# A change to a kernel

A Trainium2 kernel in raw Bass. Each change is traced through the code before it is run; then its result is given, and at the end why.

## The inputs

From the reference program:

~~~python
D_MODEL = 1024
BATCH = 1
SEQ = 512
DEPTH = 1
D_MIX = D_MODEL
M_HEADS = 4
M_HEAD_DIM = 128
D_MLSTM = M_HEADS * M_HEAD_DIM
D_GMLP = D_MIX - D_MLSTM
G_GROUPS = 4
G_DIM = D_GMLP // G_GROUPS
CHUNK = 128
CONV_K = 4
N_EXPERTS = 32
TOP_K = 4
D_FF = D_MODEL
SWIGLU_LIMIT = 7.0
SWIGLU_ALPHA = 1.702
MOE_BLOCK = 128
EPS = 1e-6
PROJ_SIZES = (D_MLSTM, D_MLSTM, D_MLSTM, D_MLSTM, M_HEADS, M_HEADS, D_GMLP, D_GMLP)
D_PROJ = sum(PROJ_SIZES)
kernel_name = "hybrid_mlstm_gmlp_moe"
_drawn_inputs = setup_inputs
def setup_inputs(seed: int = 0) -> dict:
    key = jax.random.key(seed)
    ks = jax.random.split(key, 24)
    nrm = lambda k, shape, s: jax.random.normal(k, shape, jnp.float32) * s
    L = DEPTH
    return {
        "x": nrm(ks[0], (BATCH, SEQ, D_MODEL), 1.0),
        "norm1_gain": 1.0 + nrm(ks[1], (L, D_MODEL), 0.05),
        "w_in": nrm(ks[2], (L, D_MODEL, D_PROJ), D_MODEL ** -0.5),
        "conv_qk": nrm(ks[3], (L, CONV_K, 2 * D_MLSTM), CONV_K ** -0.5),
        "b_igate": nrm(ks[4], (L, M_HEADS), 0.1),
        "b_fgate": jnp.linspace(3.0, 6.0, M_HEADS, dtype=jnp.float32)[None] + nrm(ks[5], (L, M_HEADS), 0.1),
        "mlstm_norm_gain": 1.0 + nrm(ks[6], (L, M_HEADS, M_HEAD_DIM), 0.05),
        "gmlp_ln_gain": 1.0 + nrm(ks[7], (L, D_GMLP), 0.05),
        "w_spatial": nrm(ks[8], (L, G_GROUPS, CHUNK, CHUNK), CHUNK ** -0.5),
        "b_spatial": 1.0 + nrm(ks[9], (L, G_GROUPS, CHUNK), 0.1),
        "gmlp_out_gain": 1.0 + nrm(ks[10], (L, D_GMLP), 0.05),
        "w_out": nrm(ks[11], (L, D_MIX, D_MODEL), D_MIX ** -0.5),
        "norm2_gain": 1.0 + nrm(ks[12], (L, D_MODEL), 0.05),
        "w_router": nrm(ks[13], (L, D_MODEL, N_EXPERTS), D_MODEL ** -0.5),
        "b_router": nrm(ks[14], (L, N_EXPERTS), 0.01),
        "w_up": nrm(ks[15], (L, N_EXPERTS, D_MODEL, 2 * D_FF), D_MODEL ** -0.5),
        "b_up": nrm(ks[16], (L, N_EXPERTS, 2 * D_FF), 0.02),
        "w_down": nrm(ks[17], (L, N_EXPERTS, D_FF, D_MODEL), D_FF ** -0.5),
        "b_down": nrm(ks[18], (L, N_EXPERTS, D_MODEL), 0.02),
        "final_gain": 1.0 + nrm(ks[19], (D_MODEL,), 0.05),
    }
def setup_inputs(seed=0):
    import zlib
    import numpy as np
    out = dict(_drawn_inputs(seed))
    spreads = {}
    factors = {'b_igate': 64.0, 'b_up': 6.246, 'b_down': 7.218}
    for name, (base, spread) in spreads.items():
        noise = np.random.default_rng([zlib.crc32(name.encode()), seed]).standard_normal(out[name].shape)
        drawn = base * np.exp(spread * noise) if base else spread * noise
        out[name] = __import__('jax').numpy.asarray(drawn.astype(out[name].dtype))
    for name, factor in factors.items():
        out[name] = (out[name] * factor).astype(out[name].dtype)
    return out
~~~

## The kernel

This version passes the check below. Parts that the changes do not touch are left out, as marked.

~~~python
import concourse.bass as bass
from concourse import mybir
from contextlib import ExitStack
f32 = mybir.dt.float32
f16 = mybir.dt.float16
i32 = mybir.dt.int32
u32 = mybir.dt.uint32
ALU = mybir.AluOpType
ACT = mybir.ActivationFunctionType
AXX = mybir.AxisListType.X
P = 128
T = 512
D = 1024
NT = T // P
NK = D // P
H = 4
HD = 128
DH = H * HD
NE = 32
TOPK = 4
BT = 32
# ... lines 22 to 29 left out
def hybrid_layer(nc, x, norm1_gain, w_in, conv_qk, b_igate, b_fgate, mlstm_norm_gain, gmlp_ln_gain,
# ... lines 31 to 33 left out
    with ctx:
        def sb(name, shape, dt=f32):
            return ctx.enter_context(nc.sbuf_tensor(name, shape, dt))
        def sem(name):
            return ctx.enter_context(nc.semaphore(name))
        def sems(name, n):
            return [sem(f"{name}{i}") for i in range(n)]
# ... lines 41 to 46 stand in the diff
        PIECE = 4096
        def up(par):
            return W[par][:, 0:2 * UPH].rearrange("p (k g h c) -> p k g h c", k=NK, g=2, h=2)
        def down(par):
            return W[par][:, 2 * UPH:3 * UPH].rearrange("p (k n) -> p k n", k=NK)
        ident = sb("ident", [P, P])
        n2g = sb("n2g", [P, NK])
# ... lines 54 to 75 left out
        vaug = m(NT * H * 129).rearrange("p (c h d) -> p c h d", c=NT, h=H)
        wspT = m(DH)
        lng = m(DH)
        tri, maskneg = m(P), m(P)
        rowsT = m(60)
        bg = m(8)
        gf = m(32).rearrange("p (c n) -> p c n", c=NT)
        gtmp = m(16).rearrange("p (c h) -> p c h", c=NT)
        lf = m(16)
        rtok = m(16)
        tq = m(64).rearrange("p (q c h) -> p q c h", q=4, c=NT)
        st = m(64)
        R = W[1]
        xnT = R[:, 0:4096].rearrange("p (k t) -> p k t", k=NK)
        HT = R[:, 0:2048].rearrange("p (b k t) -> p b k t", b=2, k=NK)
        HS = R[:, 2048:4096].rearrange("p (b n) -> p b n", b=2)
        qkpre = R[:, 4096:8216].rearrange("p (f t) -> p f t", f=8)
        WT = R[:, 4096:6144].rearrange("p (c n) -> p c n", c=NT)
        kw = R[:, 6144:7680].rearrange("p (c n) -> p c n", c=3)
        logits = misc[:, 1024:1152].rearrange("p (c n) -> p c n", c=NT)
        qkT = R[:, 8216:12312].rearrange("p (f t) -> p f t", f=8)
        osig = R[:, 12312:14360].rearrange("p (c n) -> p c n", c=NT)
        sigtmp = R[:, 12312:13336].rearrange("p (b n) -> p b n", b=2)
        ug = R[:, 14360:16408].rearrange("p (c n) -> p c n", c=NT)
        vg = R[:, 16408:18456].rearrange("p (c n) -> p c n", c=NT)
        G = R[:, 18456:24576]
        xin = G[:, 0:4096].rearrange("p (c n) -> p c n", c=NT)
# ... lines 103 to 107 left out
        AT = G[:, 0:1024].rearrange("p (b n) -> p b n", b=2)
# ... lines 109 to 111 left out
        negM = G[0:H, 4620:5132].rearrange("p (c t) -> p c t", c=NT)
        wr = R[:, 15384:15640].rearrange("p (k n) -> p k n", k=NK)
        rb = R[:, 15640:15672]
        wg = R[:, 13336:13592].rearrange("p (k n) -> p k n", k=NK)
# ... lines 116 to 122 stand in the diff
        S = W[0][:, 2 * UPH:3 * UPH]
        xres = S[:, 0:4096].rearrange("p (c n) -> p c n", c=NT)
        hcat = S[:, 4096:8192].rearrange("p (c n) -> p c n", c=NT)
        vsqj = G[:, 2056:2568]
# ... lines 127 to 132 stand in the diff
        off[0] = 8216
        def r(n):
            off[0] += n
            return R[:, off[0] - n:off[0]]
# ... lines 137 to 147 left out
        G16 = r(768).bitcast(f16).rearrange("p (a g) -> p a g", a=16)
# ... lines 149 to 155 stand in the diff
        tokm = r(16)
        part_i = r(4).bitcast(i32)
# ... lines 158 to 164 stand in the diff
        bbs = r(36)
        expb = r(128)
        late = r(4)
        before, heavier, turnb, turn = r(36), r(32), r(32), r(4)
# ... lines 169 to 173 left out
        iota16 = r(48).bitcast(f16)
        lo16, hi16 = r(8).bitcast(f16), r(8).bitcast(f16)
        tok_s, gate_s = r(48).bitcast(f16)[0:BT, :], r(96)[0:BT, :]
        spread16 = r(64).bitcast(f16)[0:BT, :].rearrange("p (j t) -> p j t", j=H)
        spread = r(128)[0:BT, :].rearrange("p (j t) -> p j t", j=H)
# ... lines 179 to 186 left out
        B = [ctx.enter_context(nc.psum_tensor(f"B{i}", [P, 512], f32)) for i in range(8)]
        s_tile = sems("s_tile", NT)
        s_place, s_atp, s_order = sem("s_place"), sem("s_atp"), sem("s_order")
        s_gb, s_gtab, s_small_tab, s_spread, s_g32 = (sem("s_gb"), sem("s_gtab"), sem("s_small_tab"), sem("s_spread"),
                                                      sem("s_g32"))
# ... lines 192 to 200 stand in the diff
        s_proj, s_pev = sem("s_proj"), sem("s_pev")
        s_conv, s_sig, s_qk = sem("s_conv"), sem("s_sig"), sem("s_qk")
        s_vnm, s_vsq, s_vh = sem("s_vnm"), sem("s_vsq"), sem("s_vh")
        s_wspT, s_wspe, s_wspm = sem("s_wspT"), sem("s_wspe"), sem("s_wspm")
        s_sp, s_hg, s_hsq, s_hgr = sem("s_sp"), sem("s_hg"), sem("s_hsq"), sem("s_hgr")
        s_nm, s_s, s_k = sem("s_nm"), sem("s_s"), sem("s_k")
        s_at, s_e, s_wt, s_kw = sem("s_at"), sem("s_e"), sem("s_wt"), sem("s_kw")
        s_p, s_nd = sem("s_p"), sem("s_nd")
# ... lines 209 to 211 left out
        s_nT, s_nTe, s_lg, s_lge = sem("s_nT"), sem("s_nTe"), sem("s_lg"), sem("s_lge")
        s_rowst = sems("s_rowst", 2)
        s_trash = sem("s_trash")
        s_rc, s_v8, s_ex = sem("s_rc"), sem("s_v8"), sem("s_ex")
# ... lines 216 to 233 left out
        s_xr, s_vr, s_hsr, s_lr, s_hr = sem("s_xr"), sem("s_vr"), sem("s_hsr"), sem("s_lr"), sem("s_hr")
# ... lines 235 to 237 left out
            def link(ins):
                n[0] += 1
                ins.then_inc(ch[name], 1)
                eng.wait_ge(ch[name], n[0])
            return link
        def wcols(c0):
            return w_in[0, :, c0:c0 + 512].rearrange("(k p) n -> p k n", p=P)
# ... lines 245 to 252 left out
        def load_bias_up(eng, par, e):
            src = b_up[0, e].rearrange("e (a j c) -> (e j) a c", j=H, c=128)
            eng.dma_start(bias_up[par][0:P:BT, :].rearrange("p (a c) -> p a c", c=128), src).then_inc(s_bu[par], 16)
        def load_bias_dn(eng, par, e):
            src = b_down[0, e].rearrange("e (j c) -> (e j) c", j=H)
            eng.dma_start(bias_dn[par][0:P:BT, :], src).then_inc(s_bd[par], 16)
        block = ctx.enter_context(nc.Block())
        @block.sync
        def _(sp):
            def load_x(c):
                sp.dma_start(xin[:, c, :], x[0, P * c:P * (c + 1), :]).then_inc(s_tile[c], 16)
# ... lines 264 to 278 stand in the diff
                         yzero.unsqueeze(1).broadcast_to([P, T * TOPK * H * 2 // P, 128])).then_inc(s_yclear, 16)
            sp.wait_ge(s_proj, 24)
# ... lines 281 to 356 left out
        def _(pool):
# ... lines 358 to 360 left out
            pool.affine_select(out=ident[:], in_=ident[:], compare_op=ALU.not_equal, fill=1.0, base=0,
                               pattern=[[-1, P]], channel_multiplier=1).then_inc(s_const, 1)
            pool.memset(wg, 0.0).then_inc(s_const, 1)
            pool.memset(yzero, 0.0).then_inc(s_const, 1)
            link(pool.memset(tri, 1.0))
            pool.affine_select(out=tri, in_=tri, compare_op=ALU.is_ge, fill=0.0, base=0,
                               pattern=[[1, P]], channel_multiplier=-1).then_inc(s_const, 1)
# ... lines 368 to 376 stand in the diff
            for c in range(NT):
                pool.wait_ge(s_xsq, c + 1)
                rstd(st[:, c:c + 1], D, s_xr)
            pool.wait_ge(s_wspe, 1)
            pool.affine_select(out=wspT.rearrange("p (g t) -> p g t", g=H), in_=wspT.rearrange("p (g t) -> p g t", g=H),
                               compare_op=ALU.is_ge, fill=0.0, base=0,
                               pattern=[[0, H], [1, P]], channel_multiplier=-1).then_inc(s_wspm, 1)
# ... lines 384 to 399 left out
            pool.iota(iota_i, pattern=[[1, NBMAX]], base=0, channel_multiplier=0).then_inc(s_rc, 1)
            pool.iota(tokm_i, pattern=[[TOPK * P, NT], [1, TOPK]], base=-TOPK * T, channel_multiplier=TOPK)\
                .then_inc(s_rc, 1)
            pool.iota(part_i[:, 0:1], pattern=[[0, 1]], base=0, channel_multiplier=1).then_inc(s_rc, 1)
            pool.memset(ones, 1.0).then_inc(s_rc, 1)
            pool.memset(ones16, 1.0).then_inc(s_rc, 1)
            pool.memset(zrow, 0.0).then_inc(s_rc, 1)
            link(pool.memset(stri, 1.0))
# ... lines 408 to 417 stand in the diff
                rstd(st[:, 40 + c:41 + c], D, s_hr)
# ... lines 419 to 481 left out
        def _(act):
            link = chained(act, "act")
            rows = rows_src
            for r0, n, src in ((0, 8, norm1_gain[0].rearrange("(k p) -> k p", p=P)), (8, 4, mlstm_norm_gain[0]),
# ... lines 486 to 492 stand in the diff
                               accum_out=st[:, c:c + 1]).then_inc(s_xsq, 1)
# ... lines 494 to 531 stand in the diff
            squares = [None]
            def squares_vg(c):
                act.wait_ge(s_vnm, c + 1)
                after_squares()
                act.activation(vsqj, vg[:, c, :], ACT.Square, bias=st[:, 12 + c:13 + c],
                               accum_out=st[:, 16 + c:17 + c]).then_inc(s_vsq, 1)
                squares[0] = (s_vsq, c + 1)
            def squares_gating(c):
                act.wait_ge(s_hg, c + 1)
                after_squares()
                act.activation(vsqj, hcat[:, c, DH:D], ACT.Square, accum_out=st[:, 20 + c:21 + c]).then_inc(s_hsq, 1)
# ... lines 543 to 591 left out
            with act.Fori(0, total) as g:
                act.wait_ge(m_gl, g + 1)
                act.activation(sg, z[:, 0:256], ACT.Sigmoid, scale=ALPHA).then_inc(m_sg, 1)
            for c in range(NT):
# ... lines 596 to 598 left out
                act.activation(sqf, hfin[:, c, :], ACT.Square, accum_out=st_f[:, c:c + 1]).then_inc(f_sq, 1)
        @block.vector
        def _(dve):
            link = chained(dve, "dve")
# ... lines 603 to 618 stand in the diff
                    V.tensor_tensor(xnT[:, 4 * hf:4 * hf + 4, P * c:P * (c + 1)],
                                    B[6 + hf][:].rearrange("p (k t) -> p k t", k=4),
# ... lines 621 to 639 stand in the diff
                        ins = V.tensor_scalar(qkT[:, f, :], qkpre[:, f, 0:T], w, None, ALU.mult)
                    else:
                        ins = V.scalar_tensor_tensor(qkT[:, f, :], qkpre[:, f, j:j + T], w, qkT[:, f, :],
                                                     ALU.mult, ALU.add)
                    if j < 3:
                        link(ins)
                ins.then_inc(s_conv, 1)
            def silu(f):
# ... lines 648 to 655 stand in the diff
                V.memset(Q, 0.0)
                dve.wait_ge(s_rbT, 1)
                V.tensor_copy(bT, B[4][0:H, :].rearrange("p (c t) -> p c t", c=NT))
                link(V.tensor_copy(cm[0][:, :, 64:192], rT))
                a, d = 0, 1
                while d < P:
# ... lines 662 to 667 stand in the diff
                mpb = mp[:, 0:NT].unsqueeze(2).broadcast_to([H, NT, P])
                Mlb = Ml[:, :].unsqueeze(2).broadcast_to([H, NT, P])
                link(V.tensor_tensor(negM, cm[a][:, :, 64:192], mpb, ALU.max))
                link(V.tensor_scalar(negM, negM, -1.0, None, ALU.mult))
                Qq = [Q[32 * q:32 * q + H, :].rearrange("p (c t) -> p c t", c=NT) for q in range(4)]
                V.tensor_tensor(Qq[0], negM, mpb, ALU.add)
# ... lines 674 to 697 stand in the diff
                link(V.tensor_scalar(vg[:, c, :], vg[:, c, :], st[:, 12 + c:13 + c], st[:, 16 + c:17 + c],
                                     ALU.add, ALU.mult))
# ... lines 700 to 706 stand in the diff
                ins.then_inc(s_hg, 1)
            def gating_norm(c):
                dve.wait_ge(s_hsr, c + 1)
# ... lines 710 to 720 stand in the diff
                dve.wait_ge(s_e, c + 1)
                dve.wait_ge(s_s, c + 1)
                V.tensor_tensor(WT[:, c, :], AT[:, c % 2, :], B[3][:], ALU.mult).then_inc(s_wt, 1)
            def numerators(c):
                if c >= 1:
# ... lines 726 to 732 stand in the diff
                    else:
# ... lines 734 to 737 left out
                        V.tensor_tensor(ND[:, h, :], ND[:, h, :], b[:, 0:129], ALU.add).then_inc(s_nd, 1)
                dve.wait_ge(s_nd, H * (c + 1))
# ... lines 740 to 784 left out
            def norm_evac(c):
                for hf in range(2):
                    dve.wait_ge(s_nT, 2 * c + hf + 1)
                    V.tensor_tensor(hnT[:, c % 2, 4 * hf:4 * hf + 4, :], B[4 + hf][:].rearrange("p (k t) -> p k t", k=4),
# ... lines 789 to 799 stand in the diff
                link(V.max_index(i8[:, c, :], v8[:, c, :], logits[:, c, :]))
                link(V.tensor_copy(idxf[:, c, :], i8[:, c, 0:TOPK]))
                link(V.tensor_tensor(OH[:, c], iota_f[:, 0:NE].unsqueeze(1).broadcast_to([P, TOPK, NE]),
                                     idxf[:, c, :].unsqueeze(2).broadcast_to([P, TOPK, NE]), ALU.is_equal))
                link(V.tensor_reduce(Mk[:, c, :], OH[:, c].rearrange("p k e -> p e k"), AXX, ALU.add))
                V.tensor_copy(Mk16[:, c, :], Mk[:, c, :]).then_inc(s_mk, 1)
# ... lines 806 to 824 left out
            for step, c in ((heads, 0), (vg_mean, 0), (heads_gate, 0), (heads, 1), (heads_gate, 1), (vg_norm, 0),
                            (heads, 2), (vg_mean, 1), (heads_gate, 2), (heads, 3), (vg_norm, 1), (heads_gate, 3),
                            (vg_mean, 2), (gating, 0), (vg_norm, 2), (gating, 1), (gating_norm, 0), (vg_mean, 3),
# ... lines 828 to 840 stand in the diff
                    for j in range(H):
                        q = slice(BT * j, BT * (j + 1))
# ... lines 843 to 850 left out
                if c == NT - 1:
# ... lines 852 to 873 stand in the diff
            dve.wait_ge(s_cnt, 2)
            link(V.scalar_tensor_tensor(rk[:, 3:4], ranks[:, 3:4, 0], 1.0, Mk[:, 3:4, 0], ALU.add, ALU.mult))
            V.tensor_scalar(pick[0][:, 3, :], lanes, rk[:, 3:4], st[:, 43:44], ALU.is_equal, ALU.mult).then_inc(s_pick, 1)
# ... lines 877 to 881 left out
            V.tensor_scalar(nbb[0:NE, P:P + NE], ones[0:NE, 0:NE], late[0:NE, 0:1], None, ALU.mult).then_inc(s_ranked, 1)
# ... lines 883 to 1030 left out
            def add_residual(c):
                dve.wait_ge(s_tile[c], 32)
# ... lines 1033 to 1036 left out
                    .then_inc(f_y, 1)
# ... lines 1038 to 1044 stand in the diff
                final_norm(c)
        @block.tensor
        def _(pe):
# ... lines 1048 to 1054 stand in the diff
                ins.then_inc(s_proj, 1)
# ... lines 1056 to 1065 stand in the diff
                    for k in range(4):
                        ins = nc.tensor.transpose(B[6 + hf][:, P * k:P * (k + 1)],
# ... lines 1068 to 1095 stand in the diff
                    for c in range(NT):
                        mm(B[5][0:H, P * c:P * (c + 1)], rtok[:, H * c:H * (c + 1)], ident[:], start=True, stop=True)
                        ins = mm(B[4][0:H, P * c:P * (c + 1)], lf[:, H * c:H * (c + 1)], tri, start=True, stop=True)
                    ins.then_inc(s_rbT, 1)
                if f == 6:
                    pe.wait_ge(s_q, 1)
                    picks = ident[:].rearrange("p (q n) -> p q n", q=4)[:, :, 0:H]
# ... lines 1103 to 1109 stand in the diff
            def spatial(c):
                pe.wait_ge(s_vh, c + 1)
                pe.wait_ge(*((s_hg, c) if c >= 1 else (s_wspm, 1)))
                for g in range(H):
                    ins = mm(B[7][:, P * g:P * (g + 1)], wspT[:, P * g:P * (g + 1)], vg[:, c, P * g:P * (g + 1)],
                             start=True, stop=True)
# ... lines 1116 to 1126 stand in the diff
                    ins = mm(B[3][:, P * h:P * (h + 1)], qkT[:, H + h, t], qkT[:, h, t], start=True, stop=True)
                ins.then_inc(s_s, 1)
                if c < NT - 1:
                    pe.wait_ge(*((s_kw, H * c) if c >= 1 else (s_wspe, 1)))
# ... lines 1131 to 1133 left out
            def chunk_heads(c):
                pe.wait_ge(s_wt, c + 1)
                if c < NT - 1:
# ... lines 1137 to 1145 stand in the diff
                    if c < NT - 1:
# ... lines 1147 to 1152 stand in the diff
                    pe.wait_ge(s_hTe, 2 * c)
# ... lines 1154 to 1158 left out
            def rank_of(c):
                for d in range(c + 1):
                    ins = mm(B[2][:, NE * c:NE * (c + 1)], stri16 if d == c else ones16, Mk16[:, d, :],
# ... lines 1162 to 1168 stand in the diff
                ins.then_inc(s_cnt, 1)
            def project_out(c):
                pe.wait_ge(s_hTe, 2 * c + 2)
                for n in range(2):
# ... lines 1173 to 1178 stand in the diff
                            ranks_early()
# ... lines 1180 to 1188 stand in the diff
                    pe.wait_ge(s_n2row, 64)
                for hf in range(2):
                    pe.wait_ge(s_h, 2 * c + hf + 1)
                    for k in range(4):
# ... lines 1193 to 1205 stand in the diff
                    pe.wait_ge(s_qk, 8)
                chunk_products(c)
            for c in range(NT):
# ... lines 1209 to 1216 left out
                elif c == 2:
# ... lines 1218 to 1228 stand in the diff
                    for j in range(H):
                        ins = mm(B[3][BT * j:BT * (j + 1), QC * n:QC * (n + 1)]
# ... lines 1231 to 1360 left out
~~~

## The check

Each version is built for the chip and then run in the instruction-level simulator with its race detector on. The run must end, and the outputs must be finite and agree with the reference within bounds. A version can fail by a data race, a semaphore race, a deadlock, NaN or inf, wrong values, a read of memory that it has not written, or a refusal by the build. The simulator fills memory that was never written with NaN and refuses most reads of bytes that still belong to an earlier tile.

## Change 1, to the kernel above

~~~diff
--- before.py
+++ after.py
@@ -41,6 +41,7 @@
         hres = nc.dram_tensor("hres", (NROW, QC), f32, kind="Internal").ap()
         hsrow = nc.dram_tensor("hsrow", (NROW, QC), f32, kind="Internal").ap()
         yrow = nc.dram_tensor("yrow", (YROW, QC), f32, kind="Internal").ap()
+        nmrow = nc.dram_tensor("nmrow", (H, T), f32, kind="Internal").ap()
         WSZ = 24576
         W = [sb("W0", [P, WSZ]), sb("W1", [P, WSZ])]
         UPH = NK * 2 * 512
@@ -116,7 +117,7 @@
         gpart = R[:, 16408:16920]
         fold4 = G[:, 5424:5432]
         yzero = G[:, 5480:5608]
-        sel = G[0:H, 5608:6120].rearrange("p (h t) -> p h t", h=H)
+        NM = G[:, 2568:4616].rearrange("p (h c t) -> p h c t", h=H, c=NT)
         grp = [W[0][:, 4096 * i:4096 * (i + 1)].rearrange("p (k n) -> p k n", k=NK) for i in range(6)]
         VG, VGG, QG, KG, UG, OG = range(6)
         wo = W[0][:, UPH:2 * UPH].rearrange("p (k n) -> p k n", k=NK)
@@ -127,6 +128,7 @@
         sq1k = misc[:, 0:1024]
         wsp_src = ug[:, 0, :].rearrange("p (g s) -> p g s", g=H)
         rows_src = ug[0:60, 1, 0:P]
+        rspread = ug[:, 2, :]
         yfin = W[0][:, 0:16384].rearrange("p (c n) -> p c n", c=NT)
         hfin = W[0][:, 16384:20480].rearrange("p (c n) -> p c n", c=NT)
         grow, sqf, st_f = W[0][:, 20480:21504], W[0][:, 21504:22528], W[0][:, 22528:22532]
@@ -149,7 +151,7 @@
         Ug = r(512).rearrange("p (a t) -> p a t", a=16)
         hnT = R[:, tabs0:tabs0 + 2048].rearrange("p (b k t) -> p b k t", b=2, k=NK)
         Mk = r(128).rearrange("p (c e) -> p c e", c=NT)
-        pos = r(128).rearrange("p (c e) -> p c e", c=NT)
+        strips, fold32 = r(128), r(NE)
         iota_i = r(96).bitcast(i32)
         iota_f = r(96)
         tokm_i = r(16).bitcast(i32)
@@ -158,7 +160,6 @@
         partf = r(4)
         ones = r(128)
         stri = r(128)
-        tre = r(36)
         cnt = r(8)
         cnt_i = cnt.bitcast(i32)
         nbb = r(128 + NE)
@@ -192,9 +193,9 @@
         s_rows, s_wg, s_small, s_late = sem("s_rows"), sem("s_wg"), sem("s_small"), sem("s_late")
         s_grp = sems("s_grp", 6)
         s_wo, s_xres = sem("s_wo"), sem("s_xres")
-        s_const, s_gpart, s_gparte = sem("s_const"), sem("s_gpart"), sem("s_gparte")
-        s_xsq, s_xs, s_xT, s_xTe = sem("s_xsq"), sem("s_xs"), sem("s_xT"), sem("s_xTe")
-        s_rT, s_rTe = sem("s_rT"), sem("s_rTe")
+        s_const, s_strip, s_stripe = sem("s_const"), sem("s_strip"), sem("s_stripe")
+        s_xsq, s_qev, s_xT, s_xTe = sem("s_xsq"), sem("s_qev"), sem("s_xT"), sem("s_xTe")
+        s_rT, s_vg2 = sem("s_rT"), sem("s_vg2")
         s_gates, s_gneg, s_gln, s_lf = sem("s_gates"), sem("s_gneg"), sem("s_gln"), sem("s_lf")
         s_btok, s_rtok, s_rbT, s_q, s_tq, s_tqe = (sem("s_btok"), sem("s_rtok"), sem("s_rbT"), sem("s_q"),
                                                   sem("s_tq"), sem("s_tqe"))
@@ -264,15 +265,20 @@
             def load_group(slot, c0):
                 sp.dma_start(grp[slot], wcols(c0)).then_inc(s_grp[slot], 16)
             load_x(0)
-            load_x(1)
-            load_group(VG, 1024)
-            load_x(2)
-            load_x(3)
+            sp.dma_start(grp[VG][:, 0:4, :], wcols(1024)[:, 0:4, :]).then_inc(s_grp[VG], 16)
+            sp.dma_start(grp[VG][:, 4:8, :], wcols(1024)[:, 4:8, :]).then_inc(s_vg2, 16)
+            for c in range(1, NT):
+                load_x(c)
             load_group(QG, 0)
-            sp.wait_ge(s_const, 6)
+            sp.wait_ge(s_const, 5)
             sp.dma_start(wg[:, :, 0:8], w_in[0, :, 2048:2056].rearrange("(k p) n -> p k n", p=P)).then_inc(s_wg, 16)
             for slot, c0 in ((KG, 512), (OG, 1536), (VGG, 2568), (UG, 2056)):
                 load_group(slot, c0)
+            sp.wait_ge(s_q, 1)
+            sp.dma_start(nmrow.rearrange("h (c t) -> h c t", c=NT), negM).then_inc(s_nm, 16)
+            sp.wait_ge(s_nm, 16)
+            sp.dma_start(NM.rearrange("p h c t -> p (h c t)"),
+                         nmrow.rearrange("(a h) t -> a (h t)", a=1).broadcast_to([P, H * T])).then_inc(s_nm, 16)
             sp.wait_ge(s_proj, 12)
             sp.dma_start(wo, w_out[0].rearrange("(k p) n -> p k n", p=P)).then_inc(s_wo, 16)
             sp.dma_start(yrow[0:T * TOPK * H, :].rearrange("(p r) (a n) -> p (r a) n", p=P, n=128),
@@ -368,9 +374,6 @@
             link(pool.memset(maskneg, 0.0))
             pool.affine_select(out=maskneg, in_=maskneg, compare_op=ALU.is_ge, fill=-BIG, base=0,
                                pattern=[[1, P]], channel_multiplier=-1).then_inc(s_const, 1)
-            link(pool.memset(sel, 0.0))
-            pool.affine_select(out=sel, in_=sel, compare_op=ALU.not_equal, fill=1.0, base=0,
-                               pattern=[[-1, H], [0, P]], channel_multiplier=1).then_inc(s_const, 1)
             def rstd(col, n, done):
                 link(pool.tensor_scalar(col, col, 1.0 / n, EPS, ALU.mult, ALU.add))
                 pool.tensor_tensor(col, col, half[:, 0:col.shape[1]], ALU.pow).then_inc(done, 1)
@@ -408,10 +411,7 @@
             link(pool.affine_select(out=stri, in_=stri, compare_op=ALU.is_gt, fill=0.0, base=0,
                                     pattern=[[1, P]], channel_multiplier=-1))
             pool.tensor_copy(stri16, stri).then_inc(s_rc, 1)
-            link(pool.memset(tre, 1.0))
-            pool.affine_select(out=tre, in_=tre, compare_op=ALU.is_gt, fill=0.0, base=0,
-                               pattern=[[1, 36]], channel_multiplier=-1).then_inc(s_rc, 1)
-            pool.wait_ge(s_rc, 8)
+            pool.wait_ge(s_rc, 7)
             pool.dma_start(hsrow[T * H:NROW, :], zrow).then_inc(s_trash, 16)
             for c in range(NT):
                 pool.wait_ge(s_h2, c + 1)
@@ -486,7 +486,7 @@
                                (12, 4, gmlp_out_gain[0].rearrange("(k p) -> k p", p=P)),
                                (16, 8, norm2_gain[0].rearrange("(k p) -> k p", p=P)),
                                (24, 32, conv_qk[0].rearrange("j (f p) -> (j f) p", p=P)), (56, 4, b_spatial[0])):
-                act.dma_start(rows[r0:r0 + n, :], src).then_inc(s_rows, 16)
+                act.dma_start(rows[r0:r0 + n, :], src).then_inc(s_rows if r0 == 0 else s_small, 16)
             for c in range(NT):
                 act.wait_ge(s_tile[c], 16)
                 act.activation(qkT[:, 2 * c:2 * c + 2, :], xin[:, c, :].rearrange("p (a n) -> p a n", a=2), ACT.Square,
@@ -494,38 +494,31 @@
             act.dma_start(bg[:, 0:4], b_igate.broadcast_to([P, H])).then_inc(s_gb, 16)
             act.dma_start(bg[:, 4:8], b_fgate.broadcast_to([P, H])).then_inc(s_gb, 16)
             act.dma_start(lng, gmlp_ln_gain.broadcast_to([P, DH])).then_inc(s_small, 16)
-            act.dma_start(wsp_src, w_spatial[0].rearrange("g t s -> t g s")).then_inc(s_late, 16)
+            act.dma_start(wsp_src, w_spatial[0].rearrange("g t s -> t g s")).then_inc(s_small, 16)
             for c in range(NT):
                 act.wait_ge(s_proj, 1 + c)
-                act.activation(vaug[:, c, :, 0:HD], B[c % 2][:].rearrange("p (h d) -> p h d", h=H), ACT.Copy)\
-                    .then_inc(s_pev, 1)
-            for n in range(8):
-                act.wait_ge(s_proj, n + 5)
-                act.activation(qkpre[:, n, 3:515], B[n % 2][:], ACT.Copy).then_inc(s_pev, 1)
-                if n == 0:
-                    act.wait_ge(s_gneg, 1)
-                    link(act.activation(gtmp, gtmp, ACT.Exp))
-                    act.activation(gtmp, gtmp, ACT.Ln, bias=1.0).then_inc(s_gln, 1)
-                if n >= 1:
-                    f = n - 1
-                    act.wait_ge(s_conv, f + 1)
-                    if f >= 2:
-                        act.wait_ge(s_qk, f - 1)
-                    act.activation(sigtmp[:, f % 2, :], qkT[:, f, :], ACT.Sigmoid).then_inc(s_sig, 1)
-            act.wait_ge(s_conv, 8)
-            act.wait_ge(s_qk, 6)
-            act.activation(sigtmp[:, 1, :], qkT[:, 7, :], ACT.Sigmoid).then_inc(s_sig, 1)
+                act.wait_ge(s_xr, c + 1)
+                act.activation(vaug[:, c, :, 0:HD], B[c % 2][:].rearrange("p (h d) -> p h d", h=H), ACT.Copy,
+                               scale=st[:, c:c + 1]).then_inc(s_pev, 1)
+            act.wait_ge(s_gneg, 1)
+            link(act.activation(gtmp, gtmp, ACT.Exp))
+            act.activation(gtmp, gtmp, ACT.Ln, bias=1.0).then_inc(s_gln, 1)
+            for f in range(8):
+                act.wait_ge(s_conv, f + 1)
+                if f >= 2:
+                    act.wait_ge(s_qk, f - 1)
+                act.activation(sigtmp[:, f % 2, :], qkT[:, f, :], ACT.Sigmoid).then_inc(s_sig, 1)
             act.wait_ge(s_qk, 8)
             def sigmoid_o(c):
                 act.wait_ge(s_proj, 13 + c)
-                act.activation(osig[:, c, :], B[c % 2][:], ACT.Sigmoid).then_inc(s_pev, 1)
+                act.activation(osig[:, c, :], B[c % 2][:], ACT.Sigmoid, scale=st[:, c:c + 1]).then_inc(s_pev, 1)
             def gelu_vg(c):
                 act.wait_ge(s_proj, 17 + 2 * c)
-                act.activation(vg[:, c, :], B[0][:], ACT.Gelu_apprx_tanh, accum_out=st[:, 8 + c:9 + c])\
-                    .then_inc(s_pev, 1)
+                act.activation(vg[:, c, :], B[0][:], ACT.Gelu_apprx_tanh, scale=st[:, c:c + 1],
+                               accum_out=st[:, 8 + c:9 + c]).then_inc(s_pev, 1)
             def gelu_u(c):
                 act.wait_ge(s_proj, 18 + 2 * c)
-                act.activation(ug[:, c, :], B[1][:], ACT.Gelu_apprx_tanh).then_inc(s_pev, 1)
+                act.activation(ug[:, c, :], B[1][:], ACT.Gelu_apprx_tanh, scale=st[:, c:c + 1]).then_inc(s_pev, 1)
             def after_squares():
                 if squares[0]:
                     act.wait_ge(*squares[0])
@@ -603,16 +596,9 @@
             V = nc.vector
             V.memset(qkpre[:, :, 0:3], 0.0)
             link(V.memset(vaug[:, :, :, HD:HD + 1], 1.0))
-            def x_norm(c):
-                dve.wait_ge(s_xr, c + 1)
-                V.tensor_scalar(xin[:, c, :], xin[:, c, :], st[:, c:c + 1], None, ALU.mult).then_inc(s_xs, 1)
-            for c in range(NT):
-                x_norm(c)
-                if c == 0:
-                    dve.wait_ge(s_rT, 1)
-                    V.tensor_copy(rowsT, B[5][:, 0:60]).then_inc(s_rTe, 1)
-                    dve.wait_ge(s_rTe, 1)
-                    V.tensor_copy(n2g[:], rowsT[:, 16:24])
+            dve.wait_ge(s_rT, 1)
+            link(V.tensor_copy(rowsT[:, 0:8], B[5][:, 0:8]))
+            for c in range(NT):
                 for hf in range(2):
                     i = 2 * c + hf
                     dve.wait_ge(s_xT, i + 1)
@@ -621,19 +607,29 @@
                                     rowsT[:, 4 * hf:4 * hf + 4].unsqueeze(2).broadcast_to([P, 4, P]), ALU.mult)\
                         .then_inc(s_xTe, 1)
             V.tensor_reduce(fold4, ident[:].rearrange("p (a n) -> p n a", a=4)[:, 0:8, :], AXX, ALU.add)
-            dve.wait_ge(s_gpart, 1)
-            V.tensor_copy(gpart, B[4][:]).then_inc(s_gparte, 1)
+            dve.wait_ge(s_strip, 1)
+            V.tensor_copy(gpart, B[4][:]).then_inc(s_stripe, 1)
+            dve.wait_ge(s_rT, 2)
+            link(V.tensor_copy(rowsT[:, 8:60], B[3][:, 8:60]))
+            V.tensor_copy(n2g[:], rowsT[:, 16:24])
+            dve.wait_ge(s_rT, 3)
+            link(V.tensor_copy(rspread, B[2][:]))
             dve.wait_ge(s_gates, 1)
             dve.wait_ge(s_gb, 32)
-            link(V.tensor_tensor(gf, B[5][:, 0:32].rearrange("p (c n) -> p c n", c=NT),
-                                 bg.unsqueeze(1).broadcast_to([P, NT, 8]), ALU.add))
+            dve.wait_ge(s_xr, NT)
+            for c in range(NT):
+                link(V.scalar_tensor_tensor(gf[:, c, :], B[5][:, 8 * c:8 * (c + 1)], st[:, c:c + 1], bg,
+                                            ALU.mult, ALU.add))
             link(V.tensor_scalar(gtmp, gf[:, :, 4:8], -1.0, None, ALU.mult))
             V.tensor_tensor(gtmp, gtmp, gf[:, :, 4:8], ALU.min).then_inc(s_gneg, 1)
             dve.wait_ge(s_gln, 1)
             V.scalar_tensor_tensor(lf.rearrange("p (c h) -> p c h", c=NT), gf[:, :, 4:8], 0.0, gtmp,
                                    ALU.min, ALU.subtract).then_inc(s_lf, 1)
+            def qk_out(f):
+                dve.wait_ge(s_proj, f + 5)
+                V.tensor_tensor(qkpre[:, f, 3:515], B[f % 2][:], rspread, ALU.mult).then_inc(s_qev, 1)
             def conv(f):
-                dve.wait_ge(s_pev, f + 5)
+                dve.wait_ge(s_qev, f + 1)
                 for j in range(4):
                     w = rowsT[:, 24 + 8 * j + f:25 + 8 * j + f]
                     if j == 0:
@@ -648,8 +644,8 @@
                 dve.wait_ge(s_sig, f + 1)
                 V.scalar_tensor_tensor(qkT[:, f, :], qkT[:, f, :], 1.0 if f < 4 else HD ** -0.5,
                                        sigtmp[:, f % 2, :], ALU.mult, ALU.mult).then_inc(s_qk, 1)
-            def gates_rows():
-                rT = B[5][0:H, :].rearrange("p (c t) -> p c t", c=NT)
+            rT = B[5][0:H, :].rearrange("p (c t) -> p c t", c=NT)
+            def gates_scan():
                 V.memset(cm[0][:, :, 0:64], -BIG)
                 V.memset(cm[1][:, :, 0:64], -BIG)
                 V.memset(mp[:, 0:1], 0.0)
@@ -662,6 +658,8 @@
                     link(V.tensor_tensor(cm[1 - a][:, :, 64:192], cm[a][:, :, 64:192], cm[a][:, :, 64 - d:192 - d],
                                          ALU.max))
                     a, d = 1 - a, 2 * d
+                return a
+            def gates_rows(a):
                 for c in range(NT):
                     link(V.tensor_tensor(Ml[:, c:c + 1], mp[:, c:c + 1], cm[a][:, c, 191:192], ALU.max))
                     link(V.tensor_tensor(mp[:, c + 1:c + 2], Ml[:, c:c + 1], bT[:, c, P - 1:P], ALU.add))
@@ -674,24 +672,40 @@
                 V.tensor_tensor(Qq[1], rT, Mlb, ALU.subtract)
                 V.tensor_tensor(Qq[2], mpb, Mlb, ALU.subtract)
                 V.tensor_tensor(Qq[3], negM, bT, ALU.subtract).then_inc(s_q, 1)
-            for f in range(8):
-                if f == 2:
-                    dve.wait_ge(s_btok, 1)
-                    V.tensor_tensor(rtok.rearrange("p (c h) -> p c h", c=NT), gf[:, :, 0:4],
-                                    B[5][:, 0:16].rearrange("p (c h) -> p c h", c=NT), ALU.subtract)\
-                        .then_inc(s_rtok, 1)
-                if f == 3:
-                    gates_rows()
-                if f == 7:
-                    dve.wait_ge(s_wspT, 1)
-                    V.tensor_copy(wspT, B[4][:]).then_inc(s_wspe, 1)
-                conv(f)
-                if f >= 1:
-                    silu(f - 1)
+            qk_out(0)
+            conv(0)
+            qk_out(1)
+            conv(1)
+            silu(0)
+            dve.wait_ge(s_btok, 1)
+            V.tensor_tensor(rtok.rearrange("p (c h) -> p c h", c=NT), gf[:, :, 0:4],
+                            B[5][:, 0:16].rearrange("p (c h) -> p c h", c=NT), ALU.subtract).then_inc(s_rtok, 1)
+            qk_out(2)
+            conv(2)
+            silu(1)
+            scanned = gates_scan()
+            qk_out(3)
+            gates_rows(scanned)
+            qk_out(4)
+            conv(3)
+            silu(2)
+            conv(4)
+            silu(3)
+            qk_out(5)
+            conv(5)
+            silu(4)
+            qk_out(6)
+            conv(6)
+            silu(5)
+            dve.wait_ge(s_wspT, 1)
+            V.tensor_copy(wspT, B[4][:]).then_inc(s_wspe, 1)
+            qk_out(7)
+            conv(7)
+            silu(6)
             silu(7)
-            dve.wait_ge(s_small, 16)
+            dve.wait_ge(s_small, 112)
             def vg_mean(c):
-                dve.wait_ge(s_pev, 17 + 2 * c)
+                dve.wait_ge(s_pev, 9 + 2 * c)
                 V.tensor_scalar(st[:, 12 + c:13 + c], st[:, 8 + c:9 + c], -1.0 / DH, None, ALU.mult).then_inc(s_vnm, 1)
             def vg_norm(c):
                 dve.wait_ge(s_vr, c + 1)
@@ -700,7 +714,7 @@
                 V.tensor_tensor(vg[:, c, :], vg[:, c, :], lng, ALU.mult).then_inc(s_vh, 1)
             def gating(c):
                 dve.wait_ge(s_sp, c + 1)
-                dve.wait_ge(s_pev, 18 + 2 * c)
+                dve.wait_ge(s_pev, 10 + 2 * c)
                 for g in range(H):
                     ins = V.scalar_tensor_tensor(hcat[:, c, DH + P * g:DH + P * (g + 1)], B[7][:, P * g:P * (g + 1)],
                                                  rowsT[:, 56 + g:57 + g], ug[:, c, P * g:P * (g + 1)], ALU.add, ALU.mult)
@@ -710,11 +724,12 @@
                 V.tensor_scalar(hcat[:, c, DH:D], hcat[:, c, DH:D], st[:, 20 + c:21 + c], None, ALU.mult)\
                     .then_inc(s_hgr, 1)
             def exponents(c):
-                dve.wait_ge(s_nm, c + 1)
+                if c == 0:
+                    dve.wait_ge(s_nm, 32)
                 if c >= 2:
                     dve.wait_ge(s_wt, c - 1)
                 for h in range(H):
-                    ins = V.scalar_tensor_tensor(AT[:, c % 2, P * h:P * (h + 1)], B[2][:, P * h:P * (h + 1)],
+                    ins = V.scalar_tensor_tensor(AT[:, c % 2, P * h:P * (h + 1)], NM[:, h, c, :],
                                                  rtok[:, H * c + h:H * c + h + 1], maskneg, ALU.add, ALU.add)
                 ins.then_inc(s_at, 1)
             def weights(c):
@@ -726,7 +741,7 @@
                     dve.wait_ge(s_hm, c)
                 for h in range(H):
                     dve.wait_ge(s_p, H * c + h + 1)
-                    b = B[5 + h % 2]
+                    b = B[(5, 6, 2, 4)[h]]
                     if c == 0:
                         V.tensor_copy(Cst[:, h, :], b[:, 258:387])
                         V.tensor_copy(ND[:, h, :], b[:, 0:129]).then_inc(s_nd, 1)
@@ -789,11 +804,13 @@
                                     n2g[:, 4 * hf:4 * hf + 4].unsqueeze(2).broadcast_to([P, 4, P]), ALU.mult)\
                         .then_inc(s_nTe, 1)
             def top_experts(c):
+                dve.wait_ge(s_strip, c + 2)
+                V.tensor_copy(strips, B[6][:, 0:P]).then_inc(s_stripe, 1)
                 dve.wait_ge(s_lg, c + 1)
                 if c == 0:
                     dve.wait_ge(s_n2row, 64)
                 dve.wait_ge(s_hr, c + 1)
-                V.scalar_tensor_tensor(logits[:, c, :], B[6][:, 0:NE], st[:, 40 + c:41 + c], rb, ALU.mult, ALU.add)\
+                V.scalar_tensor_tensor(logits[:, c, :], B[7][:, 0:NE], st[:, 40 + c:41 + c], rb, ALU.mult, ALU.add)\
                     .then_inc(s_lge, 1)
                 dve.wait_ge(s_lge, c + 1)
                 link(V.max(v8[:, c, :], logits[:, c, :]))
@@ -828,13 +845,32 @@
                             (gating, 2), (vg_norm, 3), (gating_norm, 1), (cat_evac, 0), (gating, 3),
                             (gating_norm, 2), (gating_norm, 3)):
                 step(c)
-            for c in range(NT):
+            def routing_constants():
+                dve.wait_ge(s_rc, 7)
+                V.tensor_copy(iota_f, iota_i)
+                V.tensor_copy(iota16, iota_i)
+                V.tensor_copy(tokm, tokm_i)
+                V.tensor_copy(spread16, ident[0:BT, 0:BT].unsqueeze(1).broadcast_to([BT, H, BT]))
+                V.tensor_copy(spread, ident[0:BT, 0:BT].unsqueeze(1).broadcast_to([BT, H, BT]))
+                V.tensor_scalar(part_i[:, 1:2], part_i[:, 0:1], 5, None, ALU.logical_shift_right)
+                link(V.tensor_scalar(part_i[:, 2:3], part_i[:, 0:1], 31, None, ALU.bitwise_and))
+                link(V.tensor_copy(partf[:, 1:3], part_i[:, 1:3]))
+                link(V.tensor_scalar(partf[:, 3:4], partf[:, 1:2], float(T * TOPK * H), None, ALU.add))
+                V.tensor_scalar(partf[:, 2:3], partf[:, 2:3], float(H), None, ALU.mult)
+                link(V.tensor_copy(partf[:, 0:1], part_i[:, 0:1]))
+                link(V.tensor_scalar(late[:, 1:2], partf[:, 0:1], -2.0, 0.0, ALU.add, ALU.min))
+                V.scalar_tensor_tensor(late[:, 1:2], late[:, 1:2], -4096.0, partf[:, 0:1], ALU.mult, ALU.subtract)
+                link(V.tensor_scalar(expb, ones, partf[:, 0:1], None, ALU.mult))
+                V.tensor_reduce(fold32, ident[:].rearrange("p (a n) -> p n a", a=4), AXX, ALU.add)
+            for c in range(NT):
+                if c >= 1:
+                    norm_evac(c - 1)
+                    top_experts(c - 1)
                 residual(c, 0)
                 if c + 1 < NT:
                     cat_evac(c + 1)
-                if c >= 1:
-                    norm_evac(c - 1)
-                    top_experts(c - 1)
+                if c == 0:
+                    routing_constants()
                 if c == 1:
                     second_gain(0, 0)
                     second_gain(0, 1)
@@ -852,22 +888,6 @@
                     norm_evac(c)
                 if c >= 1:
                     second_gain(c, 1)
-                if c == 0:
-                    dve.wait_ge(s_rc, 8)
-                    V.tensor_copy(iota_f, iota_i)
-                    V.tensor_copy(iota16, iota_i)
-                    V.tensor_copy(tokm, tokm_i)
-                    V.tensor_copy(spread16, ident[0:BT, 0:BT].unsqueeze(1).broadcast_to([BT, H, BT]))
-                    V.tensor_copy(spread, ident[0:BT, 0:BT].unsqueeze(1).broadcast_to([BT, H, BT]))
-                    V.tensor_scalar(part_i[:, 1:2], part_i[:, 0:1], 5, None, ALU.logical_shift_right)
-                    link(V.tensor_scalar(part_i[:, 2:3], part_i[:, 0:1], 31, None, ALU.bitwise_and))
-                    link(V.tensor_copy(partf[:, 1:3], part_i[:, 1:3]))
-                    link(V.tensor_scalar(partf[:, 3:4], partf[:, 1:2], float(T * TOPK * H), None, ALU.add))
-                    V.tensor_scalar(partf[:, 2:3], partf[:, 2:3], float(H), None, ALU.mult)
-                    link(V.tensor_copy(partf[:, 0:1], part_i[:, 0:1]))
-                    link(V.tensor_scalar(late[:, 1:2], partf[:, 0:1], -2.0, 0.0, ALU.add, ALU.min))
-                    V.scalar_tensor_tensor(late[:, 1:2], late[:, 1:2], -4096.0, partf[:, 0:1], ALU.mult, ALU.subtract)
-                    link(V.tensor_scalar(expb, ones, partf[:, 0:1], None, ALU.mult))
             top_experts(NT - 1)
             V.tensor_tensor(gate, v8[:, :, 0:TOPK], v8[:, :, 0:1].broadcast_to([P, NT, TOPK]), ALU.subtract)\
                 .then_inc(s_v8, 1)
@@ -1038,7 +1058,7 @@
             for c in range(NT):
                 sums(c)
             add_residual(0)
-            dve.wait_ge(s_late, 32)
+            dve.wait_ge(s_late, 16)
             for c in range(NT):
                 if c + 1 < NT:
                     add_residual(c + 1)
@@ -1048,7 +1068,11 @@
             mm = nc.tensor.matmul
             def project(n, lhs, rhs, slot):
                 pe.wait_ge(s_grp[slot], 16)
-                if n >= 2:
+                if n >= 14:
+                    pe.wait_ge(s_pev, n - 9)
+                elif n >= 6:
+                    pe.wait_ge(s_qev, n - 5)
+                else:
                     pe.wait_ge(s_pev, n - 1)
                 for k in range(NK):
                     ins = mm(B[n % 2][:], lhs(k), rhs(k), start=(k == 0), stop=(k == NK - 1))
@@ -1056,10 +1080,10 @@
             def tokens(n, c, slot):
                 project(n, lambda k: xnT[:, k, P * c:P * (c + 1)], lambda k: grp[slot][:, k, :], slot)
             pe.wait_ge(s_const, 1)
-            pe.wait_ge(s_rows, 96)
-            nc.tensor.transpose(B[5][:, 0:60], rows_src, ident[0:60, 0:60]).then_inc(s_rT, 1)
+            pe.wait_ge(s_rows, 16)
+            nc.tensor.transpose(B[5][:, 0:8], rows_src[0:8, :], ident[0:8, 0:8]).then_inc(s_rT, 1)
             def turn_x(c):
-                pe.wait_ge(s_xs, c + 1)
+                pe.wait_ge(s_tile[c], 16)
                 for hf in range(2):
                     if c >= 1:
                         pe.wait_ge(s_xTe, 2 * c + hf - 1)
@@ -1068,28 +1092,39 @@
                                                   xin[:, c, P * (4 * hf + k):P * (4 * hf + k + 1)], ident[:])
                     ins.then_inc(s_xT, 1)
             turn_x(0)
-            turn_x(1)
-            for c in range(NT):
-                pe.wait_ge(s_xTe, 2 * c + 2)
-                tokens(c, c, VG)
-                if c + 2 < NT:
-                    turn_x(c + 2)
+            for c in range(NT):
+                if c >= 2:
+                    pe.wait_ge(s_pev, c - 1)
+                for k in range(NK):
+                    if k % 4 == 0:
+                        pe.wait_ge(s_xTe, 2 * c + k // 4 + 1)
+                        pe.wait_ge((s_grp[VG], s_vg2)[k // 4], 16)
+                    if k == 6 and c + 1 < NT:
+                        turn_x(c + 1)
+                    ins = mm(B[c % 2][:], xnT[:, k, P * c:P * (c + 1)], grp[VG][:, k, :], start=(k == 0), stop=(k == NK - 1))
+                ins.then_inc(s_proj, 1)
             pe.wait_ge(s_wg, 16)
             for k in range(NK):
                 a = k % 4
                 ins = mm(B[4][BT * a:BT * (a + 1), :], wg[:, k, :], xnT[:, k, :], start=(k < 4), stop=(k >= 4))
-            ins.then_inc(s_gpart, 1)
+            ins.then_inc(s_strip, 1)
+            pe.wait_ge(s_small, 112)
+            nc.tensor.transpose(B[3][:, 0:60], rows_src, ident[0:60, 0:60]).then_inc(s_rT, 1)
+            pe.wait_ge(s_xr, NT)
+            for c in range(NT):
+                ins = mm(B[2][:, P * c:P * (c + 1)], st[:, c:c + 1].broadcast_to([P, P]), ident[:], start=True, stop=True)
+            ins.then_inc(s_rT, 1)
             for f in range(8):
                 slot, col = (QG, KG)[f // 4], 128 * (f % 4)
                 project(4 + f, lambda k: grp[slot][:, k, col:col + 128], lambda k: xnT[:, k, :], slot)
                 if f == 0:
-                    pe.wait_ge(s_gparte, 1)
+                    pe.wait_ge(s_stripe, 1)
                     for c in range(NT):
                         ins = mm(B[5][:, 8 * c:8 * (c + 1)], gpart[:, P * c:P * (c + 1)], fold4, start=True, stop=True)
                     ins.then_inc(s_gates, 1)
                 if f == 1:
                     pe.wait_ge(s_lf, 1)
-                    pe.wait_ge(s_const, 6)
+                    pe.wait_ge(s_const, 5)
                     mm(B[5][:, 0:16], tri, lf, start=True, stop=True).then_inc(s_btok, 1)
                 if f == 2:
                     pe.wait_ge(s_rtok, 1)
@@ -1103,7 +1138,6 @@
                     for c in range(NT):
                         ins = mm(B[5][:, 16 * c:16 * (c + 1)], Q[:, P * c:P * (c + 1)], picks, start=True, stop=True)
                     ins.then_inc(s_tq, 1)
-                    pe.wait_ge(s_late, 16)
                     for g in range(H):
                         ins = nc.tensor.transpose(B[4][:, P * g:P * (g + 1)], wsp_src[:, g, :], ident[:])
                     ins.then_inc(s_wspT, 1)
@@ -1116,11 +1150,6 @@
                 ins.then_inc(s_sp, 1)
             def chunk_products(c):
                 t = slice(P * c, P * (c + 1))
-                if c >= 1:
-                    pe.wait_ge(s_at, c)
-                for h in range(H):
-                    ins = mm(B[2][:, P * h:P * (h + 1)], sel[:, h, :], negM[:, c, :], start=True, stop=True)
-                ins.then_inc(s_nm, 1)
                 if c >= 1:
                     pe.wait_ge(s_wt, c)
                 for h in range(H):
@@ -1137,9 +1166,11 @@
                     pe.wait_ge(s_kw, H * (c + 1))
                 for h in range(H):
                     i = H * c + h
-                    if i >= 2:
-                        pe.wait_ge(s_nd, i - 1)
-                    b = B[5 + h % 2]
+                    if i >= 4:
+                        pe.wait_ge(s_nd, i - 3)
+                    if i == 3:
+                        pe.wait_ge(s_kw, H * (NT - 1))
+                    b = B[(5, 6, 2, 4)[h]]
                     ins = mm(b[:, 0:129], WT[:, c, P * h:P * (h + 1)], vaug[:, c, h, :], start=True, stop=True)
                     if c >= 1:
                         ins = mm(b[:, 129:258], qkT[:, h, P * c:P * (c + 1)], Cst[:, h, :], start=True, stop=True)
@@ -1147,6 +1178,8 @@
                         ins = mm(b[:, 258:387], kw[:, c, HD * h:HD * (h + 1)], vaug[:, c, h, :], start=True, stop=True)
                     ins.then_inc(s_p, 1)
             def cat(c):
+                if c == 0:
+                    pe.wait_ge(s_nd, NT * H)
                 pe.wait_ge(s_hm, c + 1)
                 pe.wait_ge(s_hgr, c + 1)
                 if c >= 1:
@@ -1162,7 +1195,7 @@
                              start=(d == 0), stop=(d == c))
                 return ins
             def ranks_early():
-                pe.wait_ge(s_rc, 8)
+                pe.wait_ge(s_rc, 7)
                 pe.wait_ge(s_mk, NT - 1)
                 for c in range(NT - 1):
                     ins = rank_of(c)
@@ -1173,6 +1206,13 @@
                     if c >= 1:
                         pe.wait_ge(s_h, 2 * (c - 1) + n + 1)
                     for k in range(NK):
+                        if n == 0 and c >= 1:
+                            if k == 2:
+                                router_turn(c - 1)
+                            if k == 5:
+                                router_strips(c - 1)
+                            if k == 7:
+                                router_fold(c - 1)
                         ins = mm(B[n][:], HT[:, c % 2, k, :], wo[:, k, 512 * n:512 * (n + 1)],
                                  start=(k == 0), stop=(k == NK - 1))
                         if c == NT - 1 and n == 1 and k == 4:
@@ -1180,9 +1220,7 @@
                     ins.then_inc(s_out, 1)
                     if n == 0 and c + 1 < NT:
                         cat(c + 1)
-                    if n == 0 and c >= 1:
-                        router(c - 1)
-            def router(c):
+            def router_turn(c):
                 if c >= 1:
                     pe.wait_ge(s_nTe, 2 * c)
                 else:
@@ -1193,13 +1231,20 @@
                         ins = nc.tensor.transpose(B[4 + hf][:, P * k:P * (k + 1)],
                                                   xres[:, c, P * (4 * hf + k):P * (4 * hf + k + 1)], ident[:])
                     ins.then_inc(s_nT, 1)
-                if c >= 1:
-                    pe.wait_ge(s_lge, c)
+            def router_strips(c):
                 for k in range(NK):
                     if k % 4 == 0:
                         pe.wait_ge(s_nTe, 2 * c + k // 4 + 1)
-                    ins = mm(B[6][:, 0:NE], hnT[:, c % 2, k, :], wr[:, k, :], start=(k == 0), stop=(k == NK - 1))
-                ins.then_inc(s_lg, 1)
+                    a = k % 4
+                    ins = mm(B[6][BT * a:BT * (a + 1), 0:P], wr[:, k, :], hnT[:, c % 2, k, :], start=(k < 4), stop=(k >= 4))
+                ins.then_inc(s_strip, 1)
+            def router_fold(c):
+                if c >= 1:
+                    pe.wait_ge(s_lge, c)
+                else:
+                    pe.wait_ge(s_hg, NT)
+                pe.wait_ge(s_stripe, c + 2)
+                mm(B[7][:, 0:NE], strips, fold32, start=True, stop=True).then_inc(s_lg, 1)
             for c in range(NT):
                 tokens(12 + c, c, OG)
                 if c == 0:
@@ -1218,11 +1263,13 @@
                     spatial(1)
             cat(0)
             spatial(3)
-            pe.wait_ge(s_pev, 24)
+            pe.wait_ge(s_pev, 16)
             pe.wait_ge(s_wo, 16)
             for c in range(NT):
                 project_out(c)
-            router(NT - 1)
+            router_turn(NT - 1)
+            router_strips(NT - 1)
+            router_fold(NT - 1)
             def pick_rows(n, tiles):
                 for c in tiles:
                     quarters = xres[:, c, :].rearrange("p (m j i r) -> p j m r i", m=4, j=H, r=2)
~~~

### Trace

1. Hunks in order.
- New DRAM `nmrow` (4 x 512). `sel` goes, `NM` = G[2568:4616] arrives. `rspread` = ug[:, 2, :]. `pos` becomes `strips`, `fold32`; `tre` goes.
- Semaphores: `s_strip`, `s_stripe`, `s_qev`, `s_vg2` in; `s_gpart`, `s_gparte`, `s_xs`, `s_rTe` out.
- SP: VG load split, x loads reordered, `s_const` 5, negM sent through DRAM into `NM`.
- Pool: `sel` and `tre` removed, `s_rc` 7.
- ACT: rows split over `s_rows`/`s_small`, rstd moved into evacuation scales, q/k evacuation removed.
- DVE: `x_norm` removed; `qk_out`; gates split; `s_pev` renumbered; exponents read `NM`; head banks (5,6,2,4); strips in `top_experts`; loop reordered.
- PE: raw x transposed, V projection interleaved, rstd spread into B[2], router in three parts inside `project_out`.

2. Counts. `s_const`: ident, wg, yzero, tri, maskneg give 5. `s_rc`: iota, tokm, part, ones, ones16, zrow, stri16 give 7. `s_small`: five row loads (80) plus lng plus wsp give 112. `s_late` loses one DMA, so 32 becomes 16. `s_rows` is 16 for r0 = 0. `s_rT` goes 1, 2, 3, all from PE in order. All agree with the printed waits.

3. Is the maths kept when x is not normalised? The rstd is per token. V, o, vg and u have tokens on partitions, and `scale=st[:, c:c + 1]` applies it before the function. Gates: B[5] times st plus bg, with the bias unscaled. q/k have tokens on the free axis: the matmul with lhsT = st broadcast and rhs = ident gives out[m, n] = st[n], so `rspread` holds rstd along tokens. `qk_out` multiplies before the convolution, and columns 0:3 stay zero. Equal.

4. Is st ready? V evacuation c waits `s_xr` c+1. PE and DVE wait `s_xr` NT. Later ACT scales follow those waits on the same queue.

5. V projection. c=0: k=0 waits `s_xTe` 1 and `s_grp[VG]`; k=4 waits 2 and `s_vg2`; k=6 runs `turn_x(1)`, whose waits are `s_tile[1]` 16, then `s_xTe` 1 and 2. Those transposes write B[6], B[7], while the open group is in B[0], so no `has_written` bits are shared. c=2 waits `s_pev` 1 for B[0]. c=3 waits 2 and has no further turn. DVE's evacuations follow `s_xT` in the same order.

6. B[0]/B[1] reuse. n=4 waits pev 3 (V tile 2), n=5 pev 4. n=6 waits qev 1 (f=0), n=12 qev 7, n=13 qev 8. n=14 waits pev 5 = sigmoid_o(0). n=23 waits 14 = gelu_u(2), which is n=22 minus... correction: n=21 is the B[1] predecessor of 23, namely gelu_u(1), counted 12; n=22 is gelu_vg(3)'s predecessor-by-bank slot user. By count, event n (n>=12) has pev n-7, so n=21 gives 14. gelu_u(2) is n=21, since gelu_u(c) is n=17+2c. Consistent. `vg_mean` at 9+2c matches n=16+2c, `gating` 10+2c matches n=17+2c, and the total is 16.

7. Can the new DVE order deadlock? `qk_out(0)` needs proj 5 and `qk_out(1)` needs proj 6, both before PE's n=6 wait on qev 1. PE f=1 waits `s_lf`, produced earlier on DVE through ACT's Exp/Ln, which ACT runs after V only. `silu(0)`, then rtok, then `qk_out(2)` on proj 7, which PE issues before `s_rtok`. The scan waits `s_rbT`, issued at f=2. `qk_out(3)` needs n=7, `qk_out(4)` needs n=8, gated by qev 3. `s_q` precedes `qk_out(4)`, and PE wants it only at f=6. `qk_out(7)` needs n=11, gated by qev 6. ACT's sigmoid f waits `s_qk` f-1 from silu(f-2), always earlier. No cycle.

8. `rspread` lies at R 15384:15896, shared with ug tile 2 and later `wr`. Its last read is `qk_out(7)`. gelu_u(2) follows ACT's `act.wait_ge(s_qk, 8)`, hence after it.

9. NM. SP waits `s_q` 1, which follows the linked negM writes. It stores to DRAM, waits `s_nm` 16, reloads, reaches 32, and DVE waits 32. The Trainium skill demands exactly that completion wait between dependent DMAs. Row h, chunk c of the broadcast equals the old selector matmul. Does the load hit live bytes? xin[2:4] overlaps, but its transposes and squares precede `s_q` through `s_xT` and `s_xr`. vsqj ends at 2568, negM starts at 4620. Where `Q`, `cm`, `bT` sit is left out. `cm` and `bT` are finished at `s_q`; `Q` is read by PE at f=6 after `s_q`, so a `Q` inside 2568:4616 would race. The printed lines do not decide it.

10. Head banks. i=4 reuses B[5] after `s_nd` 1, i=7 B[4] after 4, i=15 B[4] after 12: each is the count of i-4. B[2]'s earlier reader, the rspread copy, precedes qev. B[4]'s earlier use appears tied to `s_kw`; PE waits 12 at i=3. All four `chunk_products` are issued before any head, so nothing on PE blocks that count. The kw writer's queue is left out, but chunk products 2 already needed `s_kw` 8. `cat(0)` waits `s_nd` 16; it already needed `s_hgr` 1, and gating_norm(0) comes after heads(3) in DVE's step list.

11. Router. Strips: four 32-partition quadrants of B[6], start for k<4, add for k>=4, legal under the quadrant rule. `fold32[p, n]` is 1 where p % 32 = n, so the fold sums four strips into B[7][token, expert]. B[7] is free after `s_hg` NT. `s_stripe` runs 1 (gates), then c+2; `s_strip` likewise to 5. `strips` is rewritten only after `s_lg` c.

12. Cycle with `project_out`? c=1, n=0: the k=2 turn needs `s_h` 2, from residual(0,1) on proj-out 0. k=5 needs DVE's norm_evac(0), now placed before residual(1,0). k=7 needs the strips copy, next on DVE. Then `s_lg`, then residual(1,0). The DVE move is what keeps this free. c=3 is alike, and ranks_early at n=1 finds `s_mk` 3. The pool wait before its iotas is left out, so the earlier `s_rc` 7 wait rests on it.

13. Allocation: `r` grows 32 and loses 36, so the end falls by 4. `fold32` takes old iota bytes, written after `s_rc`. Operands: B[5]/B[f%2] are the only PSUM input of each new DVE instruction; NM and maskneg both start at partition 0.

14. Weighing: no printed line fails. The riskiest new access is the DMA into `NM`, closed against xin by `sp.wait_ge(s_q, 1)`; its relation to `Q` is unseen. The forecast is a pass, with a data race on that region as the main residual risk.

Verdict before the run: it passes the check (chance of passing: 77 in 100).

### Result

The version passed the check. It also gave the right result on a Trainium2 chip.

## Why change 1 passed

A near version failed with a data race:

~~~text
PsumBankConflict: PSUM bank conflict (core 0): PE WRITE(B5) and the earlier DVE READ(B5) both use PSUM bank 5, partitions 0-31, and nothing orders them: the earlier instruction is DVE instruction #14 and engine PE is only synchronized with DVE instructions through #13.
Prior Instruction I-929 : DVE TensorCopy wait:S[s_rT]>=2 out=[dt.float32@misc_set+3352:[[3624, 128], [1, 52]]] in=[dt.float32@B5_set+72:[[512, 128], [1, 52]]]  update:S[chain_dve]++1
[cut]
~~~

From that version to this one:

~~~diff
--- before.py
+++ after.py
@@ -611,5 +611,5 @@
             V.tensor_copy(gpart, B[4][:]).then_inc(s_stripe, 1)
             dve.wait_ge(s_rT, 2)
-            link(V.tensor_copy(rowsT[:, 8:60], B[5][:, 72:124]))
+            link(V.tensor_copy(rowsT[:, 8:60], B[3][:, 8:60]))
             V.tensor_copy(n2g[:], rowsT[:, 16:24])
             dve.wait_ge(s_rT, 3)
@@ -1110,5 +1110,5 @@
             ins.then_inc(s_strip, 1)
             pe.wait_ge(s_small, 112)
-            nc.tensor.transpose(B[5][:, 64:124], rows_src, ident[0:60, 0:60]).then_inc(s_rT, 1)
+            nc.tensor.transpose(B[3][:, 0:60], rows_src, ident[0:60, 0:60]).then_inc(s_rT, 1)
             pe.wait_ge(s_xr, NT)
             for c in range(NT):
~~~

The late row transpose is the easiest place to break. It now writes `B[3][:, 0:60]`, and DVE reads it with `link(V.tensor_copy(rowsT[:, 8:60], B[3][:, 8:60]))`. PE's next writes to B[5] are the gate products at f == 0, behind `pe.wait_ge(s_stripe, 1)`. That increment sits on the `gpart` copy. DVE's only earlier read of B[5], `rowsT[:, 0:8]`, is linked ahead of it, so the wait covers that read.

The near version put the late transpose at `B[5][:, 64:124]`. Its DVE copy follows the `gpart` copy, so `s_stripe` at 1 does not cover it. The message says the same: DVE #14, a TensorCopy waiting `s_rT` >= 2, reads B5 while PE is synchronized only through #13. The columns are disjoint from the gates' 0:32. By the message and the Trainium skill's PSUM page, conflicts go by bank and partitions, not by columns.

In this version B[3] is next written, in the printed code, by `chunk_products`, after `pe.wait_ge(s_qk, 8)`. The linked B[3] copy precedes every `silu` that raises `s_qk`, so that wait orders the read.

The trace in hindsight. The forecast was right, but no step checked the late transpose into B[3] or the gates' write to B[5] against the DVE reads; the pass rested on other checks.
Step 6 says "n=21 ... namely gelu_u(1), counted 12"; it is gelu_u(2), counted 14, as its end says. It also calls n=22 "gelu_vg(3)'s predecessor-by-bank slot user"; n=22 is gelu_vg(3) itself, and its predecessor is n=20.
Step 13 says "B[5]/B[f%2] are the only PSUM input of each new DVE instruction"; new or changed ones also read B[3], B[2], B[6] and B[7].
Steps 9, 10 and 12 left `Q`, the kw writer and the pool wait to unseen lines; the pass shows no race or deadlock there under the checker.

To carry over. When a transpose or product is moved to another PSUM bank, find the other engine's last read of that bank and check that the next writer's wait counts a compute instruction of that engine at or after that read, even where the columns are disjoint.
